# A change to a kernel

A Trainium2 kernel in raw Bass. Each change is traced through the code before it is run; then its result is given, and at the end why.

## The inputs

From the reference program:

~~~python
D_MODEL = 1024
BATCH = 1
SEQ = 512
DEPTH = 2
HEAD_DIM = 64
RET_HEADS = 4
RET_DK = 64
RET_DV = 128
DIL_HEADS = 4
SB_HEADS = 4
MIX_WIDTH = RET_HEADS * RET_DV + DIL_HEADS * HEAD_DIM + SB_HEADS * HEAD_DIM
IN_SIZES = (RET_HEADS * RET_DK, RET_HEADS * RET_DK, RET_HEADS * RET_DV, RET_HEADS * RET_DV,
            DIL_HEADS * HEAD_DIM, DIL_HEADS * HEAD_DIM, DIL_HEADS * HEAD_DIM,
            SB_HEADS * HEAD_DIM, SB_HEADS * HEAD_DIM, SB_HEADS * HEAD_DIM)
IN_WIDTH = sum(IN_SIZES)
D_FF = 2816
BLOCK = 128
RET_CHUNK = 128
WINDOWS = (128, 512, 2048)
DILATIONS = (1, 4, 16)
ROPE_THETA = 10000.0
ALPHA = (2.0 * DEPTH) ** 0.25
BETA = (8.0 * DEPTH) ** -0.25
LN_EPS = 1e-5
GN_EPS = 1e-6
FFN_RES = 0.5
N_MOD = 9
ROT_DIM = HEAD_DIM // 4
ROPE_THETA_2 = 500000.0
A_HEADS = (D_MODEL // 2) // (2 * HEAD_DIM)
B_HEADS = (D_MODEL // 2) // HEAD_DIM
KV_LORA = D_MODEL // 4
IDX_HEADS = 4
IDX_DIM = 64
TOPK_MAX = 256
QBLOCK = 128
C_WIDTH = D_MODEL // 2
CONV_W = 3
def setup_inputs(seed=0):
    out = dict(first_inputs(seed))
    for name, value in second_inputs(seed + 1).items():
        if name != "x":
            out[name + "_2"] = value
    return out
def setup_inputs(seed=0):
    import zlib
    import numpy as np
    out = dict(_drawn_inputs(seed))
    spreads = {}
    factors = {'g_xattn_2': 8.0,
     'g_mem_2': 5.845,
     'gq_x_2': 8.0,
     'gk_x_2': 8.0,
     'lam_q1_2': 6.734,
     'lam_q2_2': 6.533,
     'g_kv_b_2': 5.274,
     'gq_b_2': 8.0,
     'gk_b_2': 8.0,
     'g_kidx_2': 3.614,
     'pool_scale_2': 3.533}
    for name, (base, spread) in spreads.items():
        noise = np.random.default_rng([zlib.crc32(name.encode()), seed]).standard_normal(out[name].shape)
        drawn = base * np.exp(spread * noise) if base else spread * noise
        out[name] = __import__('jax').numpy.asarray(drawn.astype(out[name].dtype))
    for name, factor in factors.items():
        out[name] = (out[name] * factor).astype(out[name].dtype)
    return out
~~~

## The kernel

This version passes the check below. Parts that the changes do not touch are left out, as marked.

~~~python
from contextlib import ExitStack
import numpy as np
import concourse.bass as bass
from concourse import mybir
F32 = mybir.dt.float32
F32R = mybir.dt.float32r
I32 = mybir.dt.int32
ALU = mybir.AluOpType
ACT = mybir.ActivationFunctionType
AXX = mybir.AxisListType.X
P = 128
S = 512
D = 1024
NT = D // P
ALPHA = 4.0 ** 0.25
NEG = -1e30
TAKEN = -3e38
# ... lines 18 to 25 left out
VEC = {}
def _vec_layout():
    at = 0
# ... lines 29 to 46 left out
class Queue:
    def __init__(self, key, eng, sems):
        self.key, self.eng, self.sems = key, eng, sems
        self.n, self.seen = 0, {}
    def __call__(self, waits, fn, sig=True, sem=None):
        need = []
        for k, v in flat(waits):
# ... lines 54 to 56 left out
        if sig and sem is None:
            self.n += 1
        if self.eng is not None:
# ... lines 60 to 62 left out
            if sem is not None:
                ins.then_inc(self.sems[sem], 16)
            elif sig:
                ins.then_inc(self.sems[self.key], 1)
        return (self.key, self.n)
class Slot:
    def __init__(self, ap):
        self.ap, self.w, self.busy = ap, [], False
    def done(self, *tokens):
        self.w = list(tokens)
        self.busy = False
# ... lines 74 to 79 stand in the diff
            s = self.slots[i]
            self.i += 1
            if not s.busy and i < (first or len(self.slots)):
                break
        assert not s.busy
        s.busy = True
        return s
class Prog:
    def __init__(self, nc, dram, out, plan, mem, tag):
        self.nc, self.dram, self.out, self.plan, self.tag = nc, dram, out, plan, tag
        live = plan is not None
# ... lines 91 to 98 left out
        self.HH = mem["HH"]
        self.HL = mem["HL"]
# ... lines 101 to 117 left out
        self.COS2 = mem["COS2"]
        self.SIN2 = mem["SIN2"]
        self.c1 = mem["c1"]
        self.c2 = mem["c2"]
# ... lines 122 to 124 left out
        self.ident = mem["ident"]
# ... lines 126 to 128 left out
        self.perm2 = mem["perm2"]
        self.causal = mem["causal"]
        self.strict = mem["strict"]
        self.blk = mem["blk"]
        self.col1024 = mem["col1024"]
        self.col256 = mem["col256"]
        self.col128 = mem["col128"]
        self.inv = mem["inv"]
        self.nalloc = 0
        self.order = []
        self.banks = Ring([b[:, :] for b in self.psum[0:6]])
        self.held = Ring([b[:, :] for b in self.psum[6:8]])
        self.tmp = Ring([self.TMP[:, i, :] for i in range(self.TMP.shape[1])])
        self.small = Ring([self.SM[:, i, :] for i in range(self.SM.shape[1])])
        self.newt = Slot(None)
        self.yr = Ring([self.NY[:, i, :] for i in range(2)])
        self.ndma = {}
        self.taken = 0
        self.nload = 0
        self.nsplit = 0
        self.stage_w = {}
        self.landed = {}
        self.split_of = {}
        self.wslot = [[], []]
        self.nw = 0
        self.base = []
        self.fill = []
# ... lines 156 to 162 stand in the diff
    def more_tmp(self, ctx, n):
        t = self.alloc(ctx, "xt", [P, n, S])
        new = [Slot(t[:, i, :]) for i in range(n)]
        for x in new:
            x.w = self.base
        self.tmp.slots.extend(new)
        return new
    def less_tmp(self, new):
        assert not any(x.busy for x in new)
        self.tmp.slots = [x for x in self.tmp.slots if x not in new]
    def barrier(self):
        self.base = [(q.key, q.n) for q in (self.pe, self.act, self.dve, self.pool) if q.n]
    def load(self, key, dst, src, waits=()):
        n = self.ndma.get(key, 0) + 1
        self.ndma[key] = n
        self.sp(list(waits), lambda e: e.dma_start(dst, src), sem=key)
        return (key, 16 * n)
    def issue(self, j):
        if j >= len(self.plan):
            return
        name, idx, raw = self.plan[j]
# ... lines 184 to 188 left out
    def split(self, j):
        name, idx, raw = self.plan[j]
# ... lines 191 to 194 left out
        free = self.wslot[ws]
        th = self.act([self.landed[j], free], lambda e: e.activation(wh, src, ACT.Copy))
        cut = n * 5 // 8
        t1 = self.pool([self.landed[j], th, free], lambda e: e.tensor_tensor(
            wl[:, 0:cut], src[:, 0:cut], wh[:, 0:cut].bitcast(F32), ALU.subtract))
        t2 = self.dve([self.landed[j], th, free], lambda e: e.tensor_tensor(
# ... lines 201 to 204 left out
    def take(self, name, idx, raw=False):
# ... lines 206 to 217 left out
        done = 0
# ... lines 219 to 232 left out
        wh, wl, toks, ws = self.split_of[j]
        self.ada_step()
        return j, wh, wl, toks, ws
    def release(self, ch, token):
        if self.ada_sum:
            self.ada_sum()
            self.ada_sum = None
        if self.plan is not None:
            self.wslot[ch[-1]] = [token]
# ... lines 242 to 245 left out
    def mm(self, waits, out, lhsT, rhs, start=True, stop=True, sig=False):
        return self.pe(waits, lambda e: e.matmul(out, lhsT, rhs, start=start, stop=stop,
                                                 skip_group_check=True), sig=sig)
    def mm3(self, waits, out, ah, al, bh, bl, start, stop, sig=False):
        self.mm(waits, out, ah, bh, start, False)
        self.mm([], out, ah, bl, False, False)
        return self.mm([], out, al, bh, False, stop, sig)
    def feat(self, ch, kt, nc_, t, X, xt, N=S, M=P, off=None):
        _, wh, wl, toks, _ = ch
        whv = wh[:, 0:kt * nc_].rearrange("p (k n) -> p k n", k=kt)
        wlv = wl[:, 0:kt * nc_].rearrange("p (k n) -> p k n", k=kt)
        a = t * P if off is None else off
        b = self.banks.get()
        for k in range(kt):
            tok = self.mm3([toks, xt[k], b.w], b.ap[0:M, 0:N], whv[:, k, a:a + M], wlv[:, k, a:a + M],
                           X[0][:, k, 0:N], X[1][:, k, 0:N], k == 0, k == kt - 1, sig=(k == kt - 1))
            if k % 4 == 3:
                self.tick()
        return b, tok
    def feat2(self, ch, kt, X, xt, eager=False, N=S):
        if not eager:
            for t in range(2):
                yield self.feat(ch, kt, 256, t, X, xt, N)
            return
        _, wh, wl, toks, _ = ch
        whv = wh[:, 0:kt * 256].rearrange("p (k n) -> p k n", k=kt)
        wlv = wl[:, 0:kt * 256].rearrange("p (k n) -> p k n", k=kt)
        bs = [self.banks.get(), self.banks.get()]
        tok = [None, None]
        for k in range(kt):
            for t in range(2):
                tok[t] = self.mm3([toks, xt[k], bs[t].w], bs[t].ap[:, 0:N], whv[:, k, t * P:(t + 1) * P],
                                  wlv[:, k, t * P:(t + 1) * P], X[0][:, k, 0:N], X[1][:, k, 0:N],
                                  k == 0, k == kt - 1, sig=(k == kt - 1))
            if k % 2 == 1:
                self.tick()
        yield bs[0], tok[0]
        yield bs[1], tok[1]
    def toks(self, ch, kt, nc_, tiles, X, xt, cols=None, n=None, view=None):
        _, wh, wl, toks, _ = ch
        whv = wh[:, 0:kt * nc_].rearrange("p (k n) -> p k n", k=kt)
        wlv = wl[:, 0:kt * nc_].rearrange("p (k n) -> p k n", k=kt)
        c0, n = (0, nc_) if cols is None else cols
        b = self.banks.get()
        for q, i in enumerate(tiles):
            for k in range(kt):
                tok = self.mm3([toks, xt[k], b.w], b.ap[:, q * n:(q + 1) * n],
                               X[0][:, k, i * P:(i + 1) * P], X[1][:, k, i * P:(i + 1) * P],
                               whv[:, k, c0:c0 + n], wlv[:, k, c0:c0 + n],
                               k == 0, k == kt - 1, sig=(k == kt - 1 and i == tiles[-1]))
            if n == 256:
                self.tick()
        return b, tok
    def parts(self, hi, lo, src, waits, lo_on=None, free=()):
        th = self.act([waits, list(free)], lambda e: e.activation(hi, src, ACT.Copy))
        q = lo_on or self.pool
        tl = q([waits, th, list(free)], lambda e: e.tensor_tensor(lo, src, hi.bitcast(F32), ALU.subtract))
        return [th, tl]
    def stat(self, b, col, step, src, tok, rhs, start, stop, n=1, tiles=4):
        for i in range(tiles):
            t = self.mm([tok, b.w], b.ap[:, i * step + col:i * step + col + n], src[:, i * P:(i + 1) * P],
                        rhs, start if i == 0 else False, stop, sig=(i == tiles - 1))
        return t
    def rsqrt(self, src, n, eps, waits):
        y = self.yr.get()
        d, v, u, a, g, yy = self.dve, self.NV[:, 0:n], self.NU[:, 0:n], self.NA[:, 0:n], self.NG[:, 0:n], y.ap[:, 0:n]
        t = d([waits, (d.key, d.n)], lambda e: e.tensor_scalar(v, src, eps, None, ALU.add))
        read = t
        t = d([t], lambda e: e.tensor_scalar(u, v.bitcast(I32), 1, None, ALU.logical_shift_right))
        t = d([t, y.w], lambda e: e.tensor_scalar(yy.bitcast(I32), u, -1.0, float(0x5F3759DF), ALU.mult, ALU.add))
        for _ in range(3):
            t = d([t], lambda e: e.tensor_tensor(a, yy, yy, ALU.mult))
            t = d([t], lambda e: e.scalar_tensor_tensor(g, a, -0.5, v, ALU.mult, ALU.mult))
            t = d([t], lambda e: e.scalar_tensor_tensor(yy, g, 1.5, yy, ALU.add, ALU.mult))
        return y, t, read
    def spread(self, y, cols, tok, ring=None, tiles=4):
        b = (ring or self.banks).get()
        for i in range(tiles):
            c = cols[i]
            t = self.mm([tok, b.w], b.ap[:, i * P:(i + 1) * P], y[:, c:c + 1].to_broadcast([P, P]),
                        self.ident, sig=(i == tiles - 1))
        return b, t
# ... lines 328 to 331 left out
        ch = self.take("w_ada", l * 36 + c, raw=True)
# ... lines 333 to 336 left out
        ts, last = self.ada_rows(w, c, acc, ch[2])
# ... lines 338 to 354 left out
        ts = self.dve(t, lambda e: e.tensor_tensor(a0, a0, a1, ALU.add))
# ... lines 356 to 369 left out
        at = l * 72 + 2 * c
        dst, bias = self.MOD[:, at:at + 2 * n], self.vec("b_ada", at, 2 * n)
        tm = self.dve([tok, self.vec_t], lambda e: e.tensor_tensor(dst, b.ap[:, 0:2 * n], bias, ALU.add))
# ... lines 373 to 410 left out
    def vec(self, name, i=0, n=1):
        at = VEC[name][0] + i
        return self.VEC[:, at:at + n]
# ... lines 414 to 421 left out
        self.ht = self.to_h(lambda n: [t, tsh, self.x_t[n]], s.ap, sh)
# ... lines 423 to 427 left out
        ht, prev = [], None
# ... lines 429 to 444 left out
        g, tg = self.mod(l, which)
# ... lines 446 to 476 left out
        rd, sq = [], []
# ... lines 478 to 496 left out
        y, t, read = self.rsqrt(var.ap[:, 0:4], 4, 1e-5, [tv])
# ... lines 498 to 500 left out
        last = []
# ... lines 502 to 521 left out
        tv = None
# ... lines 523 to 530 left out
        sq[n][1] = eng([t, u], lambda e: e.tensor_tensor(q.ap, q.ap, r.ap, ALU.add))
# ... lines 532 to 537 left out
        st = self.held.get()
        tv = self.stat(st, 0, 1, acc.ap, ta, self.col1024, True, True)
        acc.done(tv)
        y, t, read = self.rsqrt(st.ap[:, 0:4], 4, 1e-6, [tv])
# ... lines 542 to 544 left out
        b, tb = self.spread(y.ap, range(4), t)
        y.done(tb)
        self.ht = []
# ... lines 548 to 556 left out
    def ffn(self, kind, names, l, groups, update, mean):
        H = (self.HH, self.HL)
        self.barrier()
        base = self.base
        sums = Slot(None)
        with ExitStack() as ctx:
# ... lines 563 to 565 left out
            for gi, (g0, G) in enumerate(groups):
                AH, AL = A[gi % 2]
                at = []
                for m in range(G // 2):
                    idx = l * up_n + g0 // 2 + m
                    if kind == "swiglu":
# ... lines 572 to 580 left out
                        for t in range(2):
                            b, tok = self.feat(ch, 8, 256, t, H, self.ht)
                            q, ts = sl[t]
                            ta = self.dve([tok, ts], lambda e, q=q, b=b: e.tensor_tensor(q.ap, q.ap, b.ap, ALU.mult))
# ... lines 585 to 589 left out
                    else:
                        ch = self.take(names["up"], idx)
                        for t, (b, tok) in enumerate(self.feat2(ch, 8, H, self.ht, gi == 0 and m == 0)):
# ... lines 593 to 595 left out
                            ta = self.dve([ts], lambda e, q=q: e.tensor_tensor(q.ap, q.ap, q.ap, ALU.mult))
# ... lines 597 to 616 left out
        self.barrier()
# ... lines 618 to 642 left out
    def project_out(self, name, idx0, kt, nc_, Y, yt, update, mean):
        sums, done = Slot(None), []
        per = nc_ // P
        for c in range(NT // per):
# ... lines 647 to 652 left out
            if mean:
                last = c == NT // per - 1
# ... lines 655 to 657 left out
        self.hfree = [tok]
        return sums
    def copy_out(self, dst, b, tok, waits=(), scale=None, q=None, src=None):
        src = b.ap if src is None else src
        q = q or self.act
        if q is self.act:
            if scale is None:
                t = q([tok, list(waits)], lambda e: e.activation(dst, src, ACT.Copy))
            else:
                t = q([tok, list(waits)], lambda e: e.activation(dst, src, ACT.Copy, scale=scale))
        else:
            t = q([tok, list(waits)], lambda e: e.tensor_copy(dst, src))
        return t
    def rope(self, x, tok, perm, cos, sin, ctok=()):
        b = self.banks.get()
        tp = self.mm([tok, b.w, list(ctok)], b.ap, perm, x, sig=True)
        q = self.tmp.get()
        t1 = self.dve([tp, q.w, list(ctok)], lambda e: e.tensor_tensor(q.ap, b.ap, sin, ALU.mult))
        b.done(t1)
        t2 = self.pool([tok, tp, list(ctok)], lambda e: e.tensor_tensor(x, x, cos, ALU.mult))
        t3 = self.dve([t1, t2], lambda e: e.tensor_tensor(x, x, q.ap, ALU.add))
# ... lines 679 to 691 stand in the diff
            self.tick()
    def softmax_rows(self, src, n, bias, tok, extra=(), mask_from=None):
        q, sm = self.tmp.get(), self.small.get()
        e_, mx, nm, sm_, rc = q.ap[:, 0:n], sm.ap[:, 0:1], sm.ap[:, 1:2], sm.ap[:, 2:3], sm.ap[:, 3:4]
        if bias is not None:
            t = self.dve([tok, q.w, sm.w, list(extra)], lambda e: e.tensor_tensor_reduce(
                e_, src.ap[:, 0:n], bias, 1.0, -3e38, ALU.add, ALU.max, mx))
            src.done(t)
            t = self.dve([t], lambda e: e.tensor_scalar(nm, mx, -1.0, None, ALU.mult))
            t = self.act([t], lambda e: e.activation(e_, e_, ACT.Exp, bias=nm, accum_out=sm_))
        else:
# ... lines 703 to 707 left out
    def attend(self, Q, K, V, lo, i, n, bias, extra, out, osl, first, last, finish):
        b = self.banks.get()
        tok = self.mm([extra, b.w], b.ap[:, 0:n], Q, K, sig=True)
# ... lines 711 to 718 left out
        for j in range(n // P):
            tt = self.pe([t, b.w], lambda e, j=j: e.transpose(b.ap[:, j * P:(j + 1) * P], e_[:, j * P:(j + 1) * P], self.ident),
                         sig=(j == n // P - 1))
# ... lines 722 to 727 left out
        for j in range(n // P):
            to = self.mm([t, o.w, extra], osl(o), V(j), p.ap[:, j * P:(j + 1) * P], j == 0, j == n // P - 1,
                         sig=(j == n // P - 1))
# ... lines 731 to 733 left out
def consts():
# ... lines 735 to 753 left out
    blk = np.zeros((P, 2), f)
# ... lines 755 to 760 left out
    col = np.zeros((P, 1), f)
# ... lines 762 to 778 left out
    sel = np.zeros((P, 13 * P), f)
    for v in range(13 * P):
        sel[v // 64, v] = 1.0
    ct = np.zeros((P, 64), f)
    for g, wd in enumerate((2, 4, 8, 16)):
        ct[:, g * 16:(g + 1) * 16] = 1.0 / np.minimum(np.arange(16) + 1, wd)
    c2 = {"sel": sel, "count": ct}
    out = []
    for d in (cc, c1, c2):
        at, where = 0, {}
# ... lines 789 to 793 left out
def first_mixer(p, l):
    H = (p.HH, p.HL)
    p.barrier()
    base = p.base
    with ExitStack() as ctx:
# ... lines 799 to 804 left out
        yt = [None] * 8
# ... lines 806 to 808 left out
        def fproj(idx, dst, key, scale=None, eager=False, after=None):
            ch = p.take("w_in", l * 12 + idx)
            r = []
            for t, (b, tok) in enumerate(p.feat2(ch, 8, H, p.ht, eager)):
                r.append(p.copy_out(dst[:, t, :], b, tok, base, scale))
                b.done(r[-1])
            p.release(ch, tok)
            tk[key] = r
# ... lines 817 to 828 left out
        def keep(n, o, to, dst, waits=()):
            t = p.copy_out(dst, o, to, waits)
# ... lines 831 to 903 left out
        def ret_norm():
# ... lines 905 to 907 left out
            for h in range(4):
                dst, t = oh[h]
                tm = p.stat(st, h, 4, dst, t, p.col128, True, True)
# ... lines 911 to 914 left out
            st = p.held.get()
            prev = None
            for h in range(5):
                if h < 4:
                    dst, to = oh[h]
                    b, tb = p.spread(y.ap, [4 * i + h for i in range(4)], t)
                    td = p.dve([tb, to], lambda e: e.tensor_tensor(dst, dst, b.ap, ALU.subtract))
# ... lines 922 to 925 left out
                if prev is not None:
                    q0, ts0 = prev
                    tv = p.stat(st, h - 1, 4, q0.ap, ts0, p.col128, True, True)
                    q0.done(tv)
                prev = (q, ts)
                yield
            y.done(tb)
            y, t, read = p.rsqrt(st.ap[:, 0:16], 16, 1e-6, [tv])
            st.done(read)
            yield
            for h in range(4):
                dst, to = oh[h]
                b, tb = p.spread(y.ap, [4 * i + h for i in range(4)], t)
                g = RG[:, h, :]
                tg = p.pool([tk["rg"][h], to], lambda e: e.tensor_tensor(g, dst, g, ALU.mult))
                td = p.dve([tb, tg], lambda e: e.tensor_tensor(g, g, b.ap, ALU.mult))
# ... lines 942 to 951 left out
        def dil_units():
            for pr in range(2):
# ... lines 954 to 958 left out
                for i in range(4):
                    for c in range(2):
                        n = (i + 1) * P
                        r = slice(64 * c, 64 * c + 64)
                        yield p.attend(
# ... lines 964 to 967 left out
                            lambda o, to, pr=pr: keep(4 + pr, o, to, DQ[:, pr, :]))
# ... lines 969 to 987 left out
        fproj(6, DQ, "dq", 0.125)
        fproj(7, DK, "dk")
        roped(DQ, "dq", "dil")
        roped(DK, "dk", "dil")
        last = tproj(8, DV, 0, "dv")
        p.hfree = [last]
        p.pipeline(dil_units())
        for i, n in enumerate((6, 7, 0, 1, 2, 3, 4, 5)):
            src, t = kept[n]
            yt[n] = p.parts(p.HH[:, n, :], p.HL[:, n, :], src, [t], (p.pool, p.dve)[i % 2], p.hfree)
        s, ts = p.gate(l, 5, 1.0)
        r = p.project_out("w_out", l * 4, 8, 256, H, yt, lambda n, b, tok: p.update_gated(n, b, tok, s, ts), "ln")
        s.done(p.x_t[7])
# ... lines 1001 to 1014 stand in the diff
    base = p.base
    with ExitStack() as ctx:
        QA, KA, VA = (p.alloc(ctx, n, [P, 4, S]) for n in ("qa", "ka", "va"))
        QB, KB, VB = (p.alloc(ctx, n, [P, 4, S]) for n in ("qb", "kb", "vb"))
        QI, KI = p.alloc(ctx, "qi", [P, 2, S]), p.alloc(ctx, "ki", [P, S])
# ... lines 1020 to 1172 stand in the diff
            n = (i + 1) * P
            sub = []
            for c in range(2):
                r = slice(64 * c, 64 * c + 64)
                b = p.banks.get()
                tok = p.mm([qa[h], ka[h], b.w], b.ap[:, 0:n], QA[r, h, i * P:(i + 1) * P], KA[r, h, 0:n], sig=True)
                sub.append(p.softmax_rows(b, n, p.causal[:, 384 - i * P:S], tok))
            yield
            (q0, s0, t0), (q1, s1, t1) = sub
            e0, e1 = q0.ap[:, 0:n], q1.ap[:, 0:n]
            t0 = p.dve([t0], lambda e: e.reciprocal(s0.ap[:, 3:4], s0.ap[:, 2:3]))
            t1 = p.dve([t1], lambda e: e.reciprocal(s1.ap[:, 3:4], s1.ap[:, 2:3]))
            t0 = p.dve([t0], lambda e: e.tensor_scalar(e0, e0, s0.ap[:, 3:4], None, ALU.mult))
            t1 = p.dve([t1, p.lam_t], lambda e: e.tensor_tensor(s1.ap[:, 4:5], s1.ap[:, 3:4], lam, ALU.mult))
# ... lines 1187 to 1192 left out
            for j in range(i + 1):
                tt = p.pe([t, b.w], lambda e, j=j: e.transpose(b.ap[:, j * P:(j + 1) * P], e0[:, j * P:(j + 1) * P], p.ident),
                          sig=(j == i))
            q0.done(tt)
            pt = p.tmp.get()
            t = p.act([tt, pt.w], lambda e: e.activation(pt.ap[:, 0:n], b.ap[:, 0:n], ACT.Copy))
            b.done(t)
            yield
            if not cell:
                cell.append(p.held.get())
            o = cell[0]
            for j in range(i + 1):
                to = p.mm([t, o.w, va], o.ap[:, i * P:(i + 1) * P], VA[:, j, h * P:(h + 1) * P], pt.ap[:, j * P:(j + 1) * P],
                          j == 0, j == i, sig=(j == i))
            pt.done(to)
            if i == 3:
                dst = QA[:, h, :]
# ... lines 1210 to 1254 stand in the diff
        def b_units():
            for pr in range(4):
                cell = []
                def out(cell=cell):
                    if not cell:
                        cell.append(p.held.get())
                    return cell[0]
                for i in range(4):
                    for c in range(2):
                        n = (i + 1) * P
                        r = slice(64 * c, 64 * c + 64)
                        bias = p.causal[:, 384:S] if i == 0 else BM[:, bm_at[i]:bm_at[i] + n]
                        yield p.attend(
                            QB[r, pr, i * P:(i + 1) * P], KB[r, pr, 0:n],
                            lambda j, pr=pr, c=c: VB[:, j, 64 * (2 * pr + c):64 * (2 * pr + c) + 64],
# ... lines 1270 to 1276 stand in the diff
def odd_mixer(p):
    H = (p.HH, p.HL)
    p.barrier()
    base = p.base
    with ExitStack() as ctx:
        GB, GC = p.alloc(ctx, "gb", [P, 4, S]), p.alloc(ctx, "gc", [P, 4, S])
        U = p.alloc(ctx, "u", [P, 4, S + 2])
        Z = p.alloc(ctx, "z", [P, 4, S + 16])
        SA, SB = p.alloc(ctx, "sa", [P, S + 16]), p.alloc(ctx, "sbb", [P, S + 16])
        tz = p.pool([base], lambda e: e.memset(U[:, :, 0:2], 0.0))
        tz2 = p.pool([base], lambda e: e.memset(Z[:, :, 0:16], 0.0))
        tz3 = p.pool([base], lambda e: e.memset(SA[:, 0:16], 0.0))
        tz4 = p.pool([base], lambda e: e.memset(SB[:, 0:16], 0.0))
# ... lines 1290 to 1308 left out
        p.hfree = [tok]
        yt = [None] * 8
# ... lines 1311 to 1318 left out
        ch = p.take("w_pool", 0)
        pv = []
        prev = list(zt)
        for g, wd in enumerate((2, 4, 8, 16)):
# ... lines 1323 to 1331 left out
            t1 = p.dve([t1, p.c2_t], lambda e, q=q, src=src, g=g: e.tensor_tensor(
                q.ap[:, 0:16], src[:, 16:32], p.c2("count")[:, g * 16:(g + 1) * 16], ALU.mult))
            prev = [t1]
            t1 = p.dve([t1], lambda e, q=q, g=g: e.tensor_tensor(q.ap, q.ap, Z[:, g, 16:S + 16], ALU.subtract))
# ... lines 1336 to 1338 left out
            _, wh, wl, toks, _ = ch
# ... lines 1340 to 1348 left out
    p.barrier()
    return r
def cross(p, l, sums):
    H = (p.HH, p.HL)
    p.barrier()
    base = p.base
    M = 256
    with ExitStack() as ctx:
# ... lines 1357 to 1360 left out
        st = p.held.get()
        for k in range(8):
            q = p.tmp.get()
            ts = p.act([tl, q.w], lambda e, q=q, k=k: e.activation(q.ap[:, 0:M], MT[:, k, :], ACT.Square))
            tv = p.stat(st, 0, 1, q.ap, ts, p.col1024, k == 0, k == 7, tiles=2)
            q.done(tv)
        y, t, read = p.rsqrt(st.ap[:, 0:2], 2, 1e-6, [tv])
        st.done(read)
        b, tb = p.spread(y.ap, range(2), t, tiles=2)
# ... lines 1370 to 1400 left out
        y, t, read = p.rsqrt(stk.ap[:, 0:8], 8, 1e-6, [tvk])
# ... lines 1402 to 1412 left out
        pend = []
# ... lines 1414 to 1423 left out
        p.hfree = [tok]
        for n, q, ts in pend:
            tvq = p.stat(stq, n, 4, q.ap, ts, p.col128, True, True)
            q.done(tvq)
        y, t, read = p.rsqrt(stq.ap[:, 0:16], 16, 1e-6, [tvq])
        stq.done(read)
        sg = p.small.get()
        tg = p.dve([sg.w], lambda e: e.tensor_scalar(sg.ap[:, 0:1], p.vec("gq_x", l), 128.0 ** -0.5, None, ALU.mult))
# ... lines 1432 to 1439 left out
        yt = [None] * 4
# ... lines 1441 to 1443 left out
        def units():
            for h in range(4):
                cell = []
                def out(cell=cell):
                    if not cell:
                        cell.append(p.held.get())
                    return cell[0]
                for i in range(4):
                    yield p.attend(QX[:, h, i * P:(i + 1) * P], KX[:, h, :],
                                   lambda j, h=h: VX[:, j, h * P:(h + 1) * P], 0, i, M, None, [qx[h], kx[h], vx], out,
                                   lambda o, i=i: o.ap[:, i * P:(i + 1) * P], i == 0, i == 3,
                                   lambda o, to, h=h: emit(h, o, to))
        p.pipeline(units())
        r = p.project_out("wo_x", l * 2, 4, 512, H, yt, p.update_plain, "rms")
    p.barrier()
# ... lines 1459 to 1466 left out
    tb = p.mm([t, b.w, p.cc_t], b.ap, p.one[0:1, :].to_broadcast([1, P]), r[0:1, :], sig=True)
    ta = p.dve([tb], lambda e: e.tensor_scalar(ang, b.ap, p.inv, None, ALU.mult))
    b.done(ta)
    toks = []
    t = ta
    for dst, shift in ((p.SIN2, 0.0), (p.COS2, 0.25)):
# ... lines 1473 to 1480 left out
        ts = p.act([t, p.base], lambda e, dst=dst: e.activation(dst, r, ACT.Sin))
# ... lines 1482 to 1484 left out
    p.rope_t = toks
# ... lines 1486 to 1489 left out
    tb = p.mm([t, b.w], b.ap[:, 0:2], p.one[0:64, :].to_broadcast([64, P]), s.ap[0:64, 0:2], sig=True)
# ... lines 1491 to 1493 left out
    p.lam_t = p.dve([t], lambda e: e.tensor_scalar(p.LAM[:, 0:1], s.ap[:, 4:5], -(0.8 - 0.6), None, ALU.add))
    s.done(p.lam_t)
def whole(p):
    p.mod_t = {}
    p.vec_t = p.load("vec", p.VEC[:, :], p.dram["vecs"])
# ... lines 1499 to 1527 left out
    p.barrier()
    p.c2_t = p.load("c2", p.C[:, 1024:1024 + p.c2n], p.dram["c2"], p.base)
# ... lines 1530 to 1541 left out
def build(nc, dram, out, tables):
    ctx = ExitStack()
    with ctx:
        def sb(name, shape, dt=F32):
            return ctx.enter_context(nc.sbuf_tensor("s_" + name, shape, dt))
        (cc, ccw), (c1, c1w), (c2, c2w) = tables
# ... lines 1548 to 1550 left out
        mem["HH"], mem["HL"] = sb("hh", [P, NT, S], F32R), sb("hl", [P, NT, S], F32R)
# ... lines 1552 to 1565 left out
        for k, (at, n) in ccw.items():
# ... lines 1567 to 1572 left out
        mem["sems"] = {k: ctx.enter_context(nc.semaphore("q_" + k)) for k in SEMS}
# ... lines 1574 to 1590 left out
    def put(name, parts):
        arr[name] = np.ascontiguousarray(np.concatenate(parts, 0))
# ... lines 1593 to 1601 left out
    order = [e[:, 0:1024], e[:, 1536:2048], e[:, 2048:2560], e[:, 1024:1536]]
    put("w_in_e", [_tiles(w, 256) for w in order])
    ki, wi = e[:, 2560:2624], e[:, 2624:2628]
    put("w_kiwi", [_tiles(np.concatenate([ki, ki, wi], 1), 132)])
    put("w_kv_up", [_tiles(a["w_kv_up_b_2"][0], 1024)])
# ... lines 1607 to 1642 left out
~~~

## The check

Each version is built for the chip and then run in the instruction-level simulator with its race detector on. The run must end, and the outputs must be finite and agree with the reference within bounds. A version can fail by a data race, a semaphore race, a deadlock, NaN or inf, wrong values, a read of memory that it has not written, or a refusal by the build. The simulator fills memory that was never written with NaN and refuses most reads of bytes that still belong to an earlier tile.

## Change 1, to the kernel above

~~~diff
--- before.py
+++ after.py
@@ -74,6 +74,8 @@
 class Ring:
     def __init__(self, aps):
         self.slots, self.i = [Slot(a) for a in aps], 0
+    def free(self):
+        return sum(not s.busy for s in self.slots)
     def get(self, first=None):
         for _ in self.slots:
             i = self.i % len(self.slots)
@@ -156,7 +158,7 @@
         self.hfree = []
         self.ada_acc, self.ada_sum = None, None
         self.every, self.since = 0, 0
-        self.bg, self.active, self.depth = [], [], 5
+        self.bg, self.active, self.depth, self.spare = [], [], 5, 0
     def alloc(self, ctx, name, shape, dt=F32):
         self.nalloc += 1
         return ctx.enter_context(self.nc.sbuf_tensor(f"{name}_{self.tag}{self.nalloc}", shape, dt))
@@ -679,13 +681,19 @@
         q.done(t3)
         return t3
     def tick(self):
-        if self.bg and len(self.active) < self.depth:
+        while self.bg and callable(self.bg[0]) and self.bg[0]():
+            self.bg.pop(0)
+        if (self.bg and not callable(self.bg[0]) and len(self.active) < self.depth
+                and self.tmp.free() >= self.spare):
             self.active.append(self.bg.pop(0))
         keep = []
         for u in self.active:
             if next(u, "end") != "end":
                 keep.append(u)
         self.active = keep
+    def until(self, ready):
+        while not ready():
+            self.tick()
     def pipeline(self, units=()):
         self.bg.extend(units)
         while self.bg or self.active:
@@ -1001,14 +1009,6 @@
         p.less_tmp(extra)
     p.barrier()
     return r
-def head_norms(p, st, ncols, tok, seln):
-    y, t, read = p.rsqrt(st.ap[:, 0:4 * ncols], 4 * ncols, 1e-6, [tok])
-    st.done(read)
-    b = p.banks.get()
-    for i in range(4):
-        tt = p.pe([t, b.w], lambda e, i=i: e.transpose(b.ap[0:seln, i * P:(i + 1) * P],
-                                                       y.ap[:, i * ncols:i * ncols + seln], p.ident), sig=(i == 3))
-    return y, t, b, tt
 def even_mixer(p):
     H = (p.HH, p.HL)
     p.barrier()
@@ -1020,153 +1020,147 @@
         BM = p.alloc(ctx, "bm", [P, 1152])
         RT = p.alloc(ctx, "rt", [32, S])
         WI = p.alloc(ctx, "wi", [P, 4, 4])
-        CK = BM[:, 0:1024].rearrange("p (a n) -> p a n", a=2)
-        NC = 27
-        st = p.held.get()
+        ST = p.alloc(ctx, "stt", [P, 4, 16])
+        more = p.more_tmp(ctx, 1)
+        p.spare, p.depth = 4, 6
+        p.dve([p.c2_t, p.rope_t, p.lam_t], lambda e: e.nop(), sig=False)
         raw = {}
-        def fproj(idx, dst, key, col, stat=True, waits=()):
+        st_t, st_free = [], []
+        rt_free = list(base)
+        pend = []
+        def flush(col=p.blk, n=2):
+            if not pend:
+                return
+            b = p.banks.get()
+            c0 = pend[0][2]
+            w = n * len(pend)
+            for k, (q, ts, c) in enumerate(pend):
+                tv = p.stat(b, c - c0, w, q.ap, ts, col, True, True, n=n)
+                q.done(tv)
+            t = p.dve([tv, st_free, base], lambda e: e.tensor_copy(
+                ST[:, :, c0:c0 + w], b.ap[:, 0:4 * w].rearrange("p (a n) -> p a n", a=4)))
+            b.done(t)
+            st_t.append(t)
+            pend.clear()
+        def squared(b, tok, col):
+            q = p.tmp.get()
+            ts = p.act([tok, q.w], lambda e: e.activation(q.ap, b.ap, ACT.Square))
+            b.done(ts)
+            pend.append((q, ts, col))
+        def fproj(idx, dst, key, col, stat=True, eager=False):
             ch = p.take("w_in_e", idx)
-            for t, (b, tok) in enumerate(p.feat2(ch, 8, H, p.ht, idx == 0)):
-                d = dst[t]
-                tc_ = p.copy_out(d, b, tok, base)
-                last = tc_
+            flush()
+            for t, (b, tok) in enumerate(p.feat2(ch, 8, H, p.ht, eager)):
+                raw[key, t] = p.copy_out(dst[t], b, tok, base)
                 if stat:
-                    q = p.tmp.get()
-                    ts = p.act([tok, q.w], lambda e, q=q, b=b: e.activation(q.ap, b.ap, ACT.Square))
-                    last = ts
-                    if stat == "ckv":
-                        sts.append((q, ts))
-                    else:
-                        pend.append((q, ts, col + 2 * t))
-                b.done(last)
-                raw[key, t] = tc_
+                    squared(b, tok, col + 2 * t)
+                else:
+                    b.done(raw[key, t])
             p.release(ch, tok)
             return tok
-        pend, sts = [], []
-        last_stat = [None]
-        def flush():
-            while pend:
-                q, ts, col = pend.pop(0)
-                tv = p.stat(st, col, NC, q.ap, ts, p.blk, True, True, n=2)
-                q.done(tv)
-                last_stat[0] = tv
-        for i, (X, key, c0) in enumerate(((QA, "qa", 0), (KA, "ka", 8), (QB, "qb", 16))):
-            for c in range(2):
-                fproj(2 * i + c, [X[:, 2 * c, :], X[:, 2 * c + 1, :]], (key, c), c0 + 4 * c)
-                if c:
-                    flush()
-        fproj(6, [CK[:, 0, :], CK[:, 1, :]], ("ckv", 0), 26, "ckv")
-        flush()
-        for i in range(4):
-            for k in range(2):
-                tv = p.mm([sts[k][1], st.w], st.ap[:, i * NC + 26:i * NC + 27], sts[k][0].ap[:, i * P:(i + 1) * P],
-                          p.col256, k == 0, k == 1, sig=(i == 3 and k == 1))
-        for k in range(2):
-            sts[k][0].done(tv)
-        fproj(7, [QI[:, 0, :], QI[:, 1, :]], ("qi", 0), 0, False)
+        def group(n, tiles):
+            y, t, read = p.rsqrt(ST[:, :, 0:n], 4 * n, 1e-6, list(st_t))
+            st_free[:] = [read]
+            st_t.clear()
+            yield
+            b = p.banks.get()
+            for i in range(4):
+                tt = p.pe([t, b.w], lambda e, i=i: e.transpose(b.ap[0:n, i * P:(i + 1) * P],
+                                                               y.ap[:, i * n:(i + 1) * n], p.ident), sig=(i == 3))
+            y.done(tt)
+            t_rt = p.dve([tt, list(rt_free)], lambda e: e.tensor_copy(RT[0:n, :], b.ap[0:n, :]))
+            b.done(t_rt)
+            yield
+            prev = None
+            for k in range(len(tiles) + 1):
+                if k < len(tiles):
+                    x, g, tok, put = tiles[k]
+                    b = p.banks.get()
+                    tb = p.mm([t_rt, b.w, p.c2_t], b.ap, p.c2("sel")[0:n, k * P:(k + 1) * P], RT[0:n, :], sig=True)
+                    t = p.dve([tb, tok], lambda e: e.scalar_tensor_tensor(x, x, g, b.ap, ALU.mult, ALU.mult))
+                    b.done(t)
+                    rt_free[:] = [tb]
+                if prev:
+                    prev[1](p.rope(prev[0], prev[2], p.perm2, p.COS2, p.SIN2, [p.rope_t]))
+                prev = (x, put, t)
+                yield
+        def putter(lst, n):
+            def put(t):
+                lst[n] = t
+            return put
+        ki_t, qi_t = [None], [None, None]
         ch = p.take("w_kiwi", 0)
         b, tok = p.feat(ch, 8, 132, 0, H, p.ht)
         t_ki = p.copy_out(KI[:, :], b, tok, base)
-        q = p.tmp.get()
-        ts = p.act([tok, q.w], lambda e, q=q, b=b: e.activation(q.ap, b.ap, ACT.Square))
-        b.done(ts)
-        pend.append((q, ts, 24))
+        squared(b, tok, 0)
         b, tok = p.toks(ch, 8, 132, [0, 1, 2, 3], H, p.ht, cols=(128, 4))
-        t_wi = p.dve([tok, base], lambda e, b=b: e.tensor_scalar(
+        t_wi = p.dve([tok, base], lambda e: e.tensor_scalar(
             WI[:, :, :], b.ap[:, 0:16].rearrange("p (a n) -> p a n", a=4), 1.0 / 16, None, ALU.mult))
         b.done(t_wi)
         p.release(ch, tok)
+        ch = p.take("w_in_e", 7)
         flush()
-        y, ty, b, tt = head_norms(p, st, NC, [last_stat[0], tv], 26)
-        t_rt = p.dve([tt, base], lambda e, b=b: e.tensor_copy(RT[0:26, :], b.ap[0:26, :]))
-        b.done(t_rt)
+        p.bg.append(group(2, [(KI[:, :], p.vec("g_kidx"), t_ki, putter(ki_t, 0))]))
+        for t, (b, tok) in enumerate(p.feat2(ch, 8, H, p.ht)):
+            raw["qi", t] = p.copy_out(QI[:, t, :], b, tok, base)
+            b.done(raw["qi", t])
+        p.release(ch, tok)
+        p.until(lambda: ki_t[0])
+        bm_at = [None, 0, 256, 640]
+        bm_t = [None] * 4
+        def index():
+            for t in range(2):
+                qi_t[t] = p.rope(QI[:, t, :], raw["qi", t], p.perm2, p.COS2, p.SIN2, [p.rope_t])
+                yield
+            for i in (1, 2, 3):
+                n = (i + 1) * P
+                w = BM[:, bm_at[i]:bm_at[i] + n]
+                tw = None
+                for h in range(4):
+                    r = slice(64 * (h % 2), 64 * (h % 2) + 64)
+                    b = p.banks.get()
+                    tok = p.mm([qi_t, ki_t, b.w], b.ap[:, 0:n], QI[r, h // 2, i * P:(i + 1) * P], KI[r, 0:n], sig=True)
+                    q = p.tmp.get()
+                    t = p.act([tok, q.w], lambda e: e.activation(q.ap[:, 0:n], b.ap[:, 0:n], ACT.Relu))
+                    b.done(t)
+                    s = WI[:, i, h:h + 1]
+                    if h == 0:
+                        tw = p.dve([t, base, t_wi], lambda e: e.tensor_scalar(w, q.ap[:, 0:n], s, None, ALU.mult))
+                    else:
+                        tw = p.dve([t, tw], lambda e: e.scalar_tensor_tensor(w, q.ap[:, 0:n], s, w, ALU.mult, ALU.add))
+                    q.done(tw)
+                    if h % 2:
+                        yield
+                tw = p.dve([tw], lambda e: e.tensor_tensor(w, w, p.causal[:, 384 - i * P:S], ALU.add))
+                s = p.small.get()
+                for r in range(16):
+                    tm = p.dve([tw, s.w], lambda e: e.max(s.ap[:, 0:8], w))
+                    tw = p.dve([tm], lambda e: e.match_replace(w, s.ap[:, 0:8], w, TAKEN))
+                    yield
+                s.done(tw)
+                bm_t[i] = p.dve([tw], lambda e: e.tensor_scalar(w, w, -2e38, NEG, ALU.is_gt, ALU.mult))
+        p.bg.append(index())
+        small = p.small.get()
+        tg = p.dve([small.w, p.vec_t], lambda e: e.tensor_scalar(small.ap[:, 0:1], p.vec("gq_a"), 0.125, None, ALU.mult))
+        tg = p.dve([tg], lambda e: e.tensor_scalar(small.ap[:, 1:2], p.vec("gq_b"), 0.125, None, ALU.mult))
+        for i, (X, key) in enumerate(((QA, "qa"), (KA, "ka"))):
+            for c in range(2):
+                fproj(2 * i + c, [X[:, 2 * c, :], X[:, 2 * c + 1, :]], (key, c), 8 * i + 4 * c)
+        qa, ka, qb, kb = ([None] * 4 for _ in range(4))
         va = []
-        hlast = None
         for c in range(2):
             ch = p.take("w_in_e", 8 + c)
+            if c == 0:
+                flush()
+                order = [(QA, "qa", small.ap[:, 0:1], qa), (KA, "ka", p.vec("gk_a"), ka)]
+                p.bg.append(group(16, [(X[:, n, :], g, [raw[(key, n // 2), n % 2], tg], putter(lst, n))
+                                       for X, key, g, lst in order for n in range(4)]))
             for i in (0, 2):
                 b, tok = p.toks(ch, 8, 256, [i, i + 1], H, p.ht)
                 va.append(p.copy_out(VA[:, i:i + 2, 256 * c:256 * c + 256], b, tok, base,
                                      src=b.ap.rearrange("p (a n) -> p a n", a=2)))
                 b.done(va[-1])
             p.release(ch, tok)
-        p.hfree = [tok]
-        b, tb = p.spread(y.ap, [NC * i + 26 for i in range(4)], ty)
-        y.done(tb, tt)
-        ct = []
-        for k in range(2):
-            q = p.tmp.get()
-            g = p.vec("g_kv_b", k)
-            t = p.dve([tb, q.w, raw[("ckv", 0), k]], lambda e, q=q, g=g, k=k, b=b: e.scalar_tensor_tensor(
-                q.ap, CK[:, k, :], g, b.ap, ALU.mult, ALU.mult))
-            ck_read = t
-            ct.append(p.parts(p.HH[:, k, :], p.HL[:, k, :], q.ap, [t], p.dve, p.hfree))
-            q.done(*ct[k])
-        b.done(t)
-        def normed(X, rowtile, g, tok, rt_t, rt=RT, rows=26):
-            b = p.banks.get()
-            tb = p.mm([rt_t, b.w, p.c2_t], b.ap, p.c2("sel")[0:rows, rowtile * P:(rowtile + 1) * P], rt[0:rows, :], sig=True)
-            t = p.dve([tb, tok], lambda e: e.scalar_tensor_tensor(X, X, g, b.ap, ALU.mult, ALU.mult))
-            b.done(t)
-            return p.rope(X, t, p.perm2, p.COS2, p.SIN2, [p.rope_t]), tb
-        small = p.small.get()
-        g8 = small.ap[:, 0:2]
-        tg = p.dve([small.w, p.vec_t], lambda e: e.tensor_scalar(small.ap[:, 0:1], p.vec("gq_a"), 0.125, None, ALU.mult))
-        tg = p.dve([tg], lambda e: e.tensor_scalar(small.ap[:, 1:2], p.vec("gq_b"), 0.125, None, ALU.mult))
-        qa = [normed(QA[:, n, :], n, small.ap[:, 0:1], [raw[("qa", n // 2), n % 2], tg], t_rt)[0] for n in range(4)]
-        ka = [normed(KA[:, n, :], 4 + n, p.vec("gk_a"), raw[("ka", n // 2), n % 2], t_rt)[0] for n in range(4)]
-        ch = p.take("w_kv_up", 0)
-        stb = p.held.get()
-        for n in range(4):
-            b, tok = p.feat(ch, 2, 1024, n, H, ct)
-            raw["kb", n] = p.copy_out(KB[:, n, :], b, tok, base)
-            q = p.tmp.get()
-            ts = p.act([tok, q.w], lambda e, q=q, b=b: e.activation(q.ap, b.ap, ACT.Square))
-            b.done(ts)
-            tvb = p.stat(stb, 2 * n, 8, q.ap, ts, p.blk, True, True, n=2)
-            q.done(tvb)
-        vb = []
-        for i in range(4):
-            b, tok = p.toks(ch, 2, 1024, [i], H, ct, cols=(512, 512))
-            vb.append(p.copy_out(VB[:, i, :], b, tok, base))
-            b.done(vb[-1])
-        p.release(ch, tok)
-        p.hfree = [tok]
-        ki, tlast = normed(KI[:, :], 12, p.vec("g_kidx"), t_ki, t_rt)
-        qi = [p.rope(QI[:, t, :], raw[("qi", 0), t], p.perm2, p.COS2, p.SIN2, [p.rope_t]) for t in range(2)]
-        bm_at = [None, 0, 256, 640]
-        bm_t = [None] * 4
-        qb = [None] * 4
-        def index(i):
-            n = (i + 1) * P
-            w = p.tmp.get()
-            tw = None
-            for h in range(4):
-                r = slice(64 * (h % 2), 64 * (h % 2) + 64)
-                b = p.banks.get()
-                tok = p.mm([qi, ki, b.w], b.ap[:, 0:n], QI[r, h // 2, i * P:(i + 1) * P], KI[r, 0:n], sig=True)
-                q = p.tmp.get()
-                t = p.act([tok, q.w], lambda e, q=q, b=b: e.activation(q.ap[:, 0:n], b.ap[:, 0:n], ACT.Relu))
-                b.done(t)
-                s = WI[:, i, h:h + 1]
-                if h == 0:
-                    tw = p.dve([t, w.w, t_wi], lambda e, q=q, s=s: e.tensor_scalar(w.ap[:, 0:n], q.ap[:, 0:n], s, None, ALU.mult))
-                else:
-                    tw = p.dve([t, tw], lambda e, q=q, s=s: e.scalar_tensor_tensor(
-                        w.ap[:, 0:n], q.ap[:, 0:n], s, w.ap[:, 0:n], ALU.mult, ALU.add))
-                q.done(tw)
-            tw = p.dve([tw], lambda e: e.tensor_tensor(w.ap[:, 0:n], w.ap[:, 0:n], p.causal[:, 384 - i * P:S], ALU.add))
-            yield
-            s = p.small.get()
-            for r in range(16):
-                tm = p.dve([tw, s.w], lambda e: e.max(s.ap[:, 0:8], w.ap[:, 0:n]))
-                tw = p.dve([tm], lambda e: e.match_replace(w.ap[:, 0:n], s.ap[:, 0:8], w.ap[:, 0:n], TAKEN))
-                if r % 4 == 3:
-                    yield
-            s.done(tw)
-            bm = BM[:, bm_at[i]:bm_at[i] + n]
-            bm_t[i] = p.dve([tw, ck_read], lambda e: e.tensor_scalar(bm, w.ap[:, 0:n], -2e38, NEG, ALU.is_gt, ALU.mult))
-            w.done(bm_t[i])
         lam = p.LAM[:, 0:1]
         o_raw = {}
         def a_unit(h, i, cell):
@@ -1210,45 +1204,92 @@
                 t = p.copy_out(dst, o, to)
                 o.done(t)
                 o_raw[h] = (dst, t)
-        qb = [normed(QB[:, n, :], 8 + n, small.ap[:, 1:2], [raw[("qb", n // 2), n % 2], tg], t_rt)[0] for n in range(4)]
-        small.done(qb[3])
-        y, ty, b, tt = head_norms(p, stb, 8, [tvb], 8)
-        t_rt2 = p.dve([tt, (p.pe.key, p.pe.n)], lambda e, b=b: e.tensor_copy(RT[0:8, :], b.ap[0:8, :]))
-        b.done(t_rt2)
-        y.done(tt)
-        kb = [normed(KB[:, n, :], n, p.vec("gk_b"), raw["kb", n], t_rt2, rows=8)[0] for n in range(4)]
-        def spaced(g, k):
-            for _ in g:
-                for _ in range(k):
-                    yield
-        def units():
+        def a_units():
             for h in range(4):
                 cell = []
-                if h < 3:
-                    yield spaced(index(h + 1), 1)
                 for i in range(4):
                     yield a_unit(h, i, cell)
-        p.pipeline(units())
+        p.bg.append(lambda: ka[3])
+        p.bg.extend(a_units())
+        fproj(6, [KB[:, 0, :], KB[:, 1, :]], ("ckv", 0), 0)
+        sq, pend[:] = list(pend), []
+        ct = []
+        def compressed():
+            b = p.banks.get()
+            for i in range(4):
+                for k in range(2):
+                    tv = p.mm([sq[k][1], b.w], b.ap[:, i:i + 1], sq[k][0].ap[:, i * P:(i + 1) * P],
+                              p.col256, k == 0, k == 1, sig=(i == 3 and k == 1))
+            for k in range(2):
+                sq[k][0].done(tv)
+            yield
+            y, t, read = p.rsqrt(b.ap[:, 0:4], 4, 1e-6, [tv])
+            b.done(read)
+            yield
+            b, tb = p.spread(y.ap, range(4), t)
+            y.done(tb)
+            cs = []
+            for k in range(2):
+                q, x = p.tmp.get(), KB[:, k, :]
+                t = p.dve([tb, q.w, raw[("ckv", 0), k]], lambda e: e.scalar_tensor_tensor(
+                    q.ap, x, p.vec("g_kv_b", k), b.ap, ALU.mult, ALU.mult))
+                cs.append((q, t))
+            b.done(t)
+            yield
+            held.extend(cs)
+        held = []
+        p.bg.insert(0, compressed())
+        for c in range(2):
+            last = fproj(4 + c, [QB[:, 2 * c, :], QB[:, 2 * c + 1, :]], ("qb", c), 4 * c)
+        p.hfree = [last]
+        p.until(lambda: held)
+        for k, (q, t) in enumerate(held):
+            ct.append(p.parts(p.HH[:, k, :], p.HL[:, k, :], q.ap, [t], p.dve, p.hfree))
+            q.done(*ct[k])
+        ch = p.take("w_kv_up", 0)
+        flush()
+        for n in range(4):
+            b, tok = p.feat(ch, 2, 1024, n, H, ct)
+            raw["kb", n] = p.copy_out(KB[:, n, :], b, tok, base)
+            squared(b, tok, 8 + 2 * n)
+            if n % 2:
+                flush()
+            p.tick()
+        order = [(QB, lambda n: raw[("qb", n // 2), n % 2], small.ap[:, 1:2], qb), (KB, lambda n: raw["kb", n], p.vec("gk_b"), kb)]
+        p.bg.insert(0, group(16, [(X[:, n, :], g, [at(n), tg], putter(lst, n))
+                                  for X, at, g, lst in order for n in range(4)]))
+        vb = []
+        for i in range(4):
+            b, tok = p.toks(ch, 2, 1024, [i], H, ct, cols=(512, 512))
+            vb.append(p.copy_out(VB[:, i, :], b, tok, base))
+            b.done(vb[-1])
+            p.tick()
+        p.release(ch, tok)
+        p.hfree = [tok]
         yt = [None] * 8
-        st = p.held.get()
-        for h in range(4):
-            dst, t = o_raw[h]
-            q = p.tmp.get()
-            ts = p.act([t, q.w], lambda e, dst=dst, q=q: e.activation(q.ap, dst, ACT.Square))
-            tv = p.stat(st, h, 4, q.ap, ts, p.col128, True, True)
-            q.done(tv)
-        y, t, read = p.rsqrt(st.ap[:, 0:16], 16, 1e-6, [tv])
-        st.done(read)
-        sg = p.small.get()
-        tg = p.dve([sg.w], lambda e: e.tensor_scalar(sg.ap[:, 0:1], p.vec("g_sub_a"), 0.8, None, ALU.mult))
-        for h in range(4):
-            dst, to = o_raw[h]
-            b, tb = p.spread(y.ap, [4 * i + h for i in range(4)], t)
-            td = p.dve([tb, to, tg, tv], lambda e, dst=dst, b=b: e.scalar_tensor_tensor(dst, dst, sg.ap[:, 0:1], b.ap, ALU.mult, ALU.mult))
-            b.done(td)
-            yt[h] = p.parts(p.HH[:, h, :], p.HL[:, h, :], dst, [td], p.pool, p.hfree)
-        y.done(tb)
-        sg.done(td)
+        def a_norm():
+            sg = p.small.get()
+            tg = p.dve([sg.w], lambda e: e.tensor_scalar(sg.ap[:, 0:1], p.vec("g_sub_a"), 0.8, None, ALU.mult))
+            st = p.banks.get()
+            for h in range(4):
+                dst, t = o_raw[h]
+                q = p.tmp.get()
+                ts = p.act([t, q.w], lambda e: e.activation(q.ap, dst, ACT.Square))
+                yield
+                tv = p.stat(st, h, 4, q.ap, ts, p.col128, True, True)
+                q.done(tv)
+            y, t, read = p.rsqrt(st.ap[:, 0:16], 16, 1e-6, [tv])
+            st.done(read)
+            yield
+            for h in range(4):
+                dst, to = o_raw[h]
+                b, tb = p.spread(y.ap, [4 * i + h for i in range(4)], t)
+                td = p.dve([tb, to, tg, tv], lambda e: e.scalar_tensor_tensor(dst, dst, sg.ap[:, 0:1], b.ap, ALU.mult, ALU.mult))
+                b.done(td)
+                yt[h] = p.parts(p.HH[:, h, :], p.HL[:, h, :], dst, [td], p.pool, p.hfree)
+                yield
+            y.done(tb)
+            sg.done(td)
         def emit(n, o, to):
             yt[n] = p.parts(p.HH[:, n, :], p.HL[:, n, :], o.ap, [to], p.dve, p.hfree)
             o.done(*yt[n])
@@ -1270,7 +1311,14 @@
                             0, i, n, bias, [qb[pr], kb[pr], vb, bm_t[i]], out,
                             lambda o, r=r, i=i: o.ap[r, i * P:(i + 1) * P], i == 0, i == 3 and c == 1,
                             lambda o, to, pr=pr: emit(4 + pr, o, to))
+        p.bg.append(lambda: len(o_raw) == 4)
+        p.bg.append(a_norm())
+        p.bg.append(lambda: kb[3] and bm_t[3])
         p.pipeline(b_units())
+        small.done(*qa, *qb)
+        p.less_tmp(more)
+        p.spare, p.depth = 0, 5
+        p.barrier()
         r = p.project_out("w_out_e", 0, 8, 256, H, yt, p.update_plain, "rms")
     p.barrier()
     return r
~~~

### Trace

1. Hunks in order.
- `Ring.free` counts idle slots. `Prog` gains `spare`. `tick` pops callable gates, and admits a unit only if `tmp.free() >= spare`. `until` loops on `tick`.
- `head_norms` and the held `st`/`stb` banks go.
- `even_mixer` gains `ST` [P,4,16], one extra tmp tile, depth 6, spare 4 and a DVE `nop`.
- `flush`, `squared` and `fproj` gather squares into `ST`; `group` does rsqrt, `RT`, selection and rope.
- kiwi and index projections move first. `index` works in `BM` itself; `CK` goes and ckv is staged in `KB[:,0:2]`.
- a units, `compressed`, the second group, `a_norm` and b units share one background list.
- The tail adds `less_tmp` and a `barrier`.

2. `ST` columns. For QA c=0, pend holds columns 0 and 2: c0=0, w=4, and `stat(b, c - c0, w, ...)` writes bank columns 4i+0..1 and 4i+2..3. The copy fills `ST[:,:,0:4]`. KA c=1 gives 12 and 14, hence 12..15, flushed at the take of matrix 8. All 16 columns are written before `group(16)` is appended. The second `stat` in a bank clears has_written again at i=0; the Trainium skill (PSUM page) states that only bits are cleared, not data, and nothing here accumulates across the two. Sound.

3. Is `ST` overwritten before a group reads it? The kiwi group is appended after its flush, and `p.until(lambda: ki_t[0])` finishes it before `fproj(0)`. The first `group(16)` follows the flush at matrix 8; `toks` with n=256 ticks twice per call, eight ticks in all. With pend empty, the first admitting tick runs `p.rsqrt(ST...)` and sets `st_free[:] = [read]`. The next writer is the flush inside `fproj(5)`, waiting on `st_free`. The later group reads QB at 0..7 and KB at 8..15; the KB flushes come after n=1 and n=3. Closed.

4. `RT`. `t_rt` waits on `rt_free`, the last selection matmul of the earlier group. That is enough only if the earlier group has issued all its selections. It needs about 11 ticks; 8 come from VA, 4 from each of `fproj(6)`, `(4)`, `(5)`, plus `until`. The second group enters after all of them. Selection: `sel[v // 64, v]` puts tile k on rows 2k and 2k+1, so n=2 with k=0 and n=16 with k up to 7 stay in range.

5. `KB` as ckv staging. `copy_out(KB[:, k, :])` is on ACT, and the DVE product in `compressed` waits on `raw[("ckv", 0), k]`. The later ACT write of `KB[:, n, :]` waits on `tok` from `feat(ch, 2, ...)`, whose matmuls wait on `ct[0]` and `ct[1]`; those wait on the DVE products that read `KB`. The write-after-read closes through that chain.

6. `HH[:,0:2]` is overwritten by `parts(..., p.hfree)` with `hfree = [last]` of matrix 5, the last of the projections reading the old H. The Trainium skill (TensorE page) says matmuls start and complete in program order, so the earlier readers are covered. `a_norm` is appended after `p.hfree = [tok]` of w_kv_up. Closed.

7. `pipeline` does `self.bg.extend(units)`, which exhausts `b_units()` at once, so `[qb[pr], kb[pr], vb, bm_t[i]]` is evaluated then. Only four ticks follow the insertion of the second group: rsqrt, RT, tile 0, then tile 1 with the first rope. At best `qb[0]` is set; the other qb entries and all kb entries are None. The gate `kb[3] and bm_t[3]` delays issue but restores no wait. None is accepted already, since `bm_t[0]` is None on the i=0 units. Are these accesses then unordered?

8. QB and KB are last written by rope's `t3` on DVE. In step 8 of the group PE issues rope for tile 7 and waits on `tok`, the DVE product of tile 7. That product is issued in step 7 before rope of tile 6, so it follows `t3` of tiles 0 to 5: all QB, KB[0] and KB[1]. DVE is strict FIFO and its count rises per signalled instruction, so PE has observed those writes. The first b units are pr=0, needing QB[0] and KB[0]. KB[2] and KB[3] belong to pr=2 and 3, sixteen units later; PE by then has transposed probabilities whose chain includes DVE reductions issued after `t3` of `kb[3]`. Ordered transitively.

9. `BM` is written and read on DVE. The Trainium skill (VectorE page) warns that the drain does not make a same-engine read-after-write safe. The first reader is i=1, after two i=0 units, whose `nm` operation waits on their own reduction token; that count lies beyond `bm_t[3]`, which the gate puts earlier in issue. DVE has therefore waited past the mask write. Closed too, though no longer by a direct token.

10. `a_unit` is a generator body, so `qa[h], ka[h]` are read when it runs, behind `lambda: ka[3]`. The `len(o_raw) == 4` gate makes all a units issue before `a_norm` and b units, keeping the two held banks apart. Six consecutive a units can span three heads, but one starts per tick and the few yields keep fewer alive; exact counts rest on left-out lines.

11. Can `until` spin? `compressed` is inserted at index 0, ahead of any gate, and active units end and return tmp tiles. `sq` holds two tiles until it runs, so admission needs four others free; the left-out TMP size fixes that. The pool totals for tmp and small are not printed, so an assertion there cannot be shown.

12. Operands. `p.rsqrt(ST[:, :, 0:n], ...)` gives `tensor_scalar` a [P,4,n] input with a [P,4n] output: equal element counts, different ranks. The Trainium skill does not say that ranks must match. `y.ap[:, i*n:(i+1)*n]` follows that element order. The `nop` has `sig=False` and only carries waits. Growth is 256 + 2048 bytes per partition, total not formable.

13. In `compressed`, each pair i accumulates k=0 then k=1 before the next start, so clearing the bank's bits loses nothing. Its bank, `y` and tmp tiles are released with PE or DVE tokens. `less_tmp` runs after the pipeline empties and pend is flushed.

14. Weighing: no certain fault emerges. The riskiest access is PE reading QB/KB with None tokens; for QB, KB[0] and KB[1] it is closed by rope's `p.mm([tok, b.w, ...])`, which makes PE wait on a later DVE count, and for KB[2] and KB[3] by PE's transposes in the earlier b units. Remaining doubt: slot capacity and the mixed-rank operand. The forecast is a pass.

Verdict before the run: it passes the check (chance of passing: 70 in 100).

### Result

The version passed the check.

## Why change 1 passed

A near version failed with a semaphore race:

~~~text
SemaphoreRace: PE (I-20618) waits for semaphore $102 q_dve >= 2373, which can be met by DVE (I-20578) (incremented it to 2373) and also by DVE (I-20579) (incremented it to 2374): on hardware the wait may pass after either.
~~~

From that version to this one:

~~~diff
--- before.py
+++ after.py
@@ -1316,5 +1316,5 @@
         p.bg.append(lambda: kb[3] and bm_t[3])
         p.pipeline(b_units())
-        small.done(p.dve([], lambda e: e.nop()))
+        small.done(*qa, *qb)
         p.less_tmp(more)
         p.spare, p.depth = 0, 5
~~~

The line that differs is the return of the scalar slot at the end of `even_mixer`. `small` holds `gq_a` and `gq_b` times 0.125, and the DVE products in `group` read it. This version releases it with `small.done(*qa, *qb)`, which issues no instruction. Those tokens are rope's `t3`, and each follows its product through the PE rotation (`tok`, then `tp`, `t1`, `t3`), so the reads of the slot are covered.

The near version wrote `small.done(p.dve([], lambda e: e.nop()))`. With `sig` left true, the call makes a waitless nop add one to `q_dve`. The PSUM page gives the deciding rule: a nop runs on the sequencer, which waits only for dispatch, so its increment is no completion signal. The message fits: `q_dve >= 2373` can be met by I-20578 or by I-20579, which raised it to 2374. I-20579 is likely the nop and I-20578 the last DVE instruction before it, likely the subtract of `emit`'s `p.parts(..., p.dve, ...)`; the waiting PE instruction is likely a matmul of `project_out`.

The nop that remains, `p.dve([p.c2_t, p.rope_t, p.lam_t], lambda e: e.nop(), sig=False)`, signals nothing and cannot supply a false count.

On a chip. No chip run of this version is shown, and a pass in the simulator leaves that open.

The trace in hindsight. The trace never examined the release of `small`, where the near version failed; step 14 names the QB/KB reads as riskiest instead. Step 12 did close the other nop: "`sig=False` and only carries waits".

Step 13 is false in "released with PE or DVE tokens": the two product tiles are released by `q.done(*ct[k])`, and `ct[k]` includes the ACT token `th`.

Step 9's "no longer by a direct token" is likely false for i=1: `bm_t[1]` is set on the 21st advance of `index`, and 36 projection ticks precede `p.until(lambda: held)`; early admission rests on the left-out TMP size.

Steps 10 and 11 rested on left-out lines. The pass settles slot capacity and the mixed-rank `rsqrt` operand for the check.

To carry over. When a change issues a nop on a compute queue or uses one as a release token, check whether it increments that queue's semaphore: per the PSUM page its increment does not show that earlier engine work has completed.
